# A change to a kernel

A Trainium2 kernel in raw Bass. Each change is traced through the code before it is run; then its result is given, and at the end why.

## The inputs

From the reference program:

~~~python
D_MODEL = 2048
BATCH = 1
SEQ = 512
DEPTH = 1
HEAD_DIM = 64
D_RWKV = 1024
D_FOX = D_MODEL - D_RWKV
H_RWKV = D_RWKV // HEAD_DIM
H_FOX = D_FOX // HEAD_DIM
D_DECAY_LORA = 64
D_AAA_LORA = 64
D_GATE_LORA = 160
D_FF = 4 * D_MODEL
D_PLE = 256
Q_BLOCK = 128
NORM_EPS = 1e-6
GN_EPS = 64e-5
N_SHIFT = 3 * D_RWKV + D_DECAY_LORA + D_AAA_LORA + D_GATE_LORA
D_IN = N_SHIFT + 3 * D_FOX + H_FOX
RWKV_SPLITS = [D_RWKV, 2 * D_RWKV, 3 * D_RWKV, 3 * D_RWKV + D_DECAY_LORA, 3 * D_RWKV + D_DECAY_LORA + D_AAA_LORA]
FOX_SPLITS = [D_FOX, 2 * D_FOX, 3 * D_FOX]
kernel_name = "hybrid_rwkv7_fox_parallel_heads"
_drawn_inputs = setup_inputs
def setup_inputs(seed: int = 0) -> dict:
    key = jax.random.key(seed)
    ks = jax.random.split(key, 32)
    f32 = jnp.float32
    def nrm(k, shape, scale):
        return jax.random.normal(k, shape, f32) * scale
    L = DEPTH
    return {
        "x": nrm(ks[0], (BATCH, SEQ, D_MODEL), 1.0),
        "p": nrm(ks[1], (DEPTH, BATCH, SEQ, D_PLE), 1.0),
        "norm_mix": 1.0 + nrm(ks[2], (L, D_MODEL), 0.02),
        "w_in": nrm(ks[3], (L, D_MODEL, D_IN), D_MODEL ** -0.5),
        "mu_shift": 0.5 + nrm(ks[4], (L, N_SHIFT), 0.1),
        "w0": nrm(ks[5], (L, D_RWKV), 0.5),
        "w2": nrm(ks[6], (L, D_DECAY_LORA, D_RWKV), D_DECAY_LORA ** -0.5),
        "a0": nrm(ks[7], (L, D_RWKV), 0.1),
        "a2": nrm(ks[8], (L, D_AAA_LORA, D_RWKV), D_AAA_LORA ** -0.5),
        "g2": nrm(ks[9], (L, D_GATE_LORA, D_RWKV), D_GATE_LORA ** -0.5),
        "k_k": 0.85 + nrm(ks[10], (L, D_RWKV), 0.02),
        "k_a": 1.0 + nrm(ks[11], (L, D_RWKV), 0.02),
        "r_k": nrm(ks[12], (L, H_RWKV, HEAD_DIM), 0.1),
        "gn_w": 1.0 + nrm(ks[13], (L, D_RWKV), 0.02),
        "gn_b": nrm(ks[14], (L, D_RWKV), 0.02),
        "b_f": 3.0 + nrm(ks[15], (L, H_FOX), 1.0),
        "q_norm": 1.0 + nrm(ks[16], (L, HEAD_DIM), 0.02),
        "k_norm": 1.0 + nrm(ks[17], (L, HEAD_DIM), 0.02),
        "w_out": nrm(ks[18], (L, D_MODEL, D_MODEL), D_MODEL ** -0.5),
        "norm_mlp": 1.0 + nrm(ks[19], (L, D_MODEL), 0.02),
        "w_ff1": nrm(ks[20], (L, D_MODEL, D_FF), D_MODEL ** -0.5),
        "w_ff2": nrm(ks[21], (L, D_FF, D_MODEL), D_FF ** -0.5),
        "norm_ple": 1.0 + nrm(ks[22], (L, D_MODEL), 0.02),
        "w_ple_gate": nrm(ks[23], (L, D_MODEL, D_MODEL), D_MODEL ** -0.5),
        "w_ple_proj": nrm(ks[24], (L, D_PLE, D_MODEL), D_PLE ** -0.5),
        "norm_final": 1.0 + nrm(ks[25], (D_MODEL,), 0.02),
    }
def setup_inputs(seed=0):
    import zlib
    import numpy as np
    out = dict(_drawn_inputs(seed))
    spreads = {}
    factors = {'norm_mix': 3.358,
     'a0': 2.994,
     'k_k': 200.0,
     'k_a': 5.58,
     'gn_w': 58.112,
     'gn_b': 62.768,
     'q_norm': 32.492,
     'k_norm': 37.654,
     'norm_mlp': 11.604,
     'norm_ple': 200.0,
     'norm_final': 20.369,
     'p': 8.0,
     'w_ple_gate': 8.0,
     'w_ple_proj': 8.0}
    for name, (base, spread) in spreads.items():
        noise = np.random.default_rng([zlib.crc32(name.encode()), seed]).standard_normal(out[name].shape)
        drawn = base * np.exp(spread * noise) if base else spread * noise
        out[name] = __import__('jax').numpy.asarray(drawn.astype(out[name].dtype))
    for name, factor in factors.items():
        out[name] = (out[name] * factor).astype(out[name].dtype)
    return out
~~~

## The kernel

This version passes the check below. Parts that the changes do not touch are left out, as marked.

~~~python
import numpy as np
from contextlib import ExitStack
import concourse.bass as bass
from concourse import mybir
F32 = mybir.dt.float32
F32R = mybir.dt.float32r
ALU = mybir.AluOpType
ACT = mybir.ActivationFunctionType
AX = mybir.AxisListType
P = 128
D = 2048
T = 512
KT = D // P
# ... lines 14 to 22 left out
EPS = 1e-6
GN_EPS = 64e-5
UK = KT // 2
NEG = -1e30
# ... lines 27 to 39 stand in the diff
Z_LEAD = 3
DECAY = float(np.exp(-0.5))
C_ID, C_ONE, C_MASK, C_LVT, C_LVL = 0, 128, 256, 384, 448
C_BLK, C_HEAD, C_CAUS = 832, 960, 974
# ... lines 44 to 78 left out
def build(nc, x, p, norm_mix, w_in, mu_shift, w0, w2, a0, a2, g2, k_k, k_a, r_k, gn_w, gn_b, b_f, q_norm,
# ... lines 80 to 82 left out
    def sg(name):
        name = AGAIN[name][0] if name in AGAIN else name
        if name not in sems:
            sems[name] = ctx.enter_context(nc.semaphore(name))
        return sems[name]
    def past(name):
        return AGAIN[name][1]
# ... lines 90 to 109 left out
    rstd = sb("rstd", [P, T], top)
    row_at = [top[0]]
    sumsq = sb("sumsq", [P, T], top)
    sq = sb("sq", [P, 2, T], top)
# ... lines 114 to 124 left out
    acc_pair = nc.alloc_psum_tensor("acc", [P, 2, T], F32)
    acc = [acc_pair[:, i, :] for i in range(2)]
# ... lines 127 to 142 left out
    grown_v = grown_d.rearrange("k p t -> p k t")
    h_v = h_d.rearrange("k p t -> p k t")
    rows = [("norm_mix", norm_mix, 16), ("norm_mlp", norm_mlp, 16), ("norm_ple", norm_ple, 16),
# ... lines 146 to 159 left out
    w_in_v, w_out_v, ff1_v, ff2_v, gate_v = (w_view(w) for w in (w_in, w_out, w_ff1, w_ff2, w_ple_gate))
# ... lines 161 to 286 left out
    HT = T // 2
    UNITS = 7
    PAIRS = FF // (2 * P)
    RING = 3 * PAIRS // 4
    STEPS = PAIRS + RING
# ... lines 292 to 296 left out
    grown_part = sb("grown_part", [P, 2, T], [sums_at])
# ... lines 298 to 303 left out
    mix = sb("mix", [P, UNITS, NJ, T], at, F32R)
# ... lines 305 to 307 left out
    h2 = sb("h2", [P, KT, T], [base])
    stream = sb("hidden", [P, KT, 2, T], [base + 32 * 1024], F32R)
    g_hi_all = sb("g_hi_all", [P, KT, T], [base + 96 * 1024], F32R)
    g_lo_all = sb("g_lo_all", [P, KT, T], [base + 128 * 1024], F32R)
    hidden_sums = sb("hidden_sums", [P, 4, HT], [base + 162 * 1024])
    rows_y = sb("rows_y", [P, KT, T], [base + 128 * 1024])
    row_pair_of = (sumsq, tmp)
    g_hi, g_lo = ([t[:, k, :] for k in range(KT)] for t in (g_hi_all, g_lo_all))
# ... lines 316 to 322 left out
    A11, A12, S1, S2, S3, S4, A22 = range(UNITS)
# ... lines 324 to 338 left out
    Z_ODD = 2
    M_OUT = Z_TILES
    M_FF = M_OUT + KT
    M_FF2 = M_FF + STEPS * UNITS // 2
    M_GATE = M_FF2 + KT
# ... lines 344 to 350 stand in the diff
        if slot == NJ:
            return mix_last[:, u0:u0 + n, c]
        if i is None:
            return mix[:, u0:u0 + n, slot, c]
        return mix[:, u0:u0 + n, bass.ds(i + slot, 1), c].rearrange("p u a t -> p (u a) t")
    def ring_parts(u, c):
        return mix[:, u, :, c], mix_last[:, u, c]
    raw_turned = [0]
    free_after = (0, 1, 1, 3, 3, 3, 3, 4)
    turn_banks = [bank[2], bank[4], bank[5], acc[0], bank[0], acc[1], bank[1]]
# ... lines 361 to 364 left out
    last_prob_banks = [prob_banks[0][0:2] + [acc[0][:, 0:2 * P], bank[3][:, 0:P]],
                       [bank[0][:, :], bank[1][:, P:], bank[2][:, 0:2 * P], bank[1][:, 0:P]]]
    prts = [prt, pr[:, 0, :, :]]
    with nc.Block() as block:
        @block.sync
        def _(sp):
            raw_turned[0] = 0
            def unit(slot, src, n):
                sp.wait_ge(sg("w_split"), n + 1)
                sp.dma_start(w_raw[:, slot ^ raw_turned[0], :, :], src).then_inc(sg(f"w_landed{slot}"), 16)
            def stream(view, row, column, m, tiles, outer=0):
                with sp.Fori(0, tiles // 2) as i:
                    for b in range(2):
                        for s in range(2):
                            unit(s, view[:, row + s * UK:row + (s + 1) * UK, bass.ds(i * (2 * P) + (column + b * P), P)],
                                 i * 4 + outer + Z_ODD + 2 * m + 2 * b + s)
# ... lines 381 to 384 left out
            sp.dma_start(*row_pair(*rows[0])).then_inc(sg("first_landed"), 16)
            others = [row_pair(*row) for row in rows[1:]]
# ... lines 387 to 407 left out
            def pair_units(i, m, t):
                for s in range(2):
                    sp.wait_ge(sg("w_split"), i * (2 * Z_PAIR) + (Z_ODD + 2 * m + s + 1))
                    sp.sem_inc(sg("waits_taken"), 1)
                    sp.dma_start(w_raw[:, s, :, :], w_in_v[:, s * UK:(s + 1) * UK, bass.ds(i * P + (Z_COLUMNS[t] + (m - 2) // Z_PAIR * P), P)]).then_inc(
                        sg(f"w_landed{s}"), 16)
            def load_pair(i):
                sp.wait_ge(sg("side_inputs_used"), i + 1)
                sp.sem_inc(sg("waits_taken"), 1)
                sp.dma_start(wa_in[0:64, :], w2[0, :, bass.ds(i * P, P)]).then_inc(sg("side_landed"), 16)
                sp.dma_start(wa_in[64:128, :], a2[0, :, bass.ds(i * P, P)]).then_inc(sg("side_landed"), 16)
                sp.wait_ge(sg("c_stored"), 16)
                for k in range(2):
                    sp.dma_start(ncb[:, k, :], c_d[bass.ds(i * 2 + k, 1), :].broadcast_to([P, T])).then_inc(sg("side_landed"), 16)
# ... lines 422 to 425 left out
            sp.wait_ge(sg("operand_split"), KT)
            sp.wait_ge(sg("h_stored"), 64)
            for dst, src in ((xin_wa[:, 1:], z_d[0]), (xin_g[:, 1:], z_d[1]), *((xin_h[r, 1:], zo_d[0:32, :]) for r in quarters),
# ... lines 429 to 431 left out
                sp.dma_start(dst, src).then_inc(sg("once_landed"), 16)
# ... lines 433 to 497 left out
            def store_grown(i, j):
                sp.wait_ge(sg("h_ready"), i * 2 + (KT + 2 * j + 2))
# ... lines 500 to 502 left out
                sp.dma_start(h_v[:, bass.ds(2 * i + 2 * j, 2), :], h[:, bass.ds(2 * i + 2 * j, 2), :]).then_inc(sg("h_stored_again"), 16)
# ... lines 504 to 509 left out
            def load_parts(p, i=0):
                waits = ((0, 3, 1), (2, 3, 5), (1, 4, 5))
                for which, sums_made, turn in waits:
                    if p:
                        sp.wait_ge(sg("weight_sums_made"), i * 4 + (past("weight_sums_made") + 4 * (p - 1) + sums_made))
                        sp.sem_inc(sg("waits_taken"), 1)
                        sp.wait_ge(sg("w_split"), i * UNITS + (FIRST + UNITS * (p - 1) + turn + 3))
                        sp.sem_inc(sg("waits_taken"), 1)
                    if which == 0:
                        sp.dma_start(parts[:, 0, :, :], ff1_parts[:, 0, :, bass.ds(i * (2 * P) + 2 * P * p, 2 * P)]).then_inc(sg("part_landed0"), 16)
                    else:
                        sp.dma_start(parts[:, 1, :, (which - 1) * P:which * P],
                                     ff1_parts[:, 1, :, bass.ds(i * (2 * P) + (2 * P * p + (which - 1) * P), P)]).then_inc(sg(f"part_landed{which}"), 16)
            sp.wait_ge(sg("h_stored_again"), past("h_stored_again") + 16 * 5)
            sp.wait_ge(sg("squares_ready"), KT + 10)
# ... lines 525 to 530 left out
            def load_second_parts(t, which):
                p, m = PAIRS + t, t % UK
                sums_made, turn = ((3, 1), (4, 5), (3, 5))[which]
                sp.wait_ge(sg("weight_sums_made"), past("weight_sums_made") + 4 * (p - 1) + sums_made)
                sp.wait_ge(sg("w_split"), FIRST + UNITS * (p - 1) + turn + 3)
                for to, k0, n in ((m, t, UK - m), (0, (t + UK - m) % RING, m)) if m else ((0, t, UK // 2), (UK // 2, t + UK // 2, UK // 2)):
# ... lines 537 to 541 left out
            def hidden_block(u, k):
                if u in (A11, A12):
                    return hid_d[k, :, u, 0:HT].rearrange("a p t -> p a t")
                if u == A22:
                    return hid_d[k, :, 1, HT:T].rearrange("a p t -> p a t")
                return hid_sums_d[k, :, u - S1, :].rearrange("a p t -> p a t")
            def fill(n):
                u = FILL_TURN[n]
                sp.wait_ge(sg("unit_done"), FIRST + 2 + UNITS * (PAIRS - 1) + n + 1)
                if n >= 4:
                    sp.wait_ge(sg(f"refill_landed{n % 4}"), past(f"refill_landed{n % 4}") + 32)
                sp.dma_start(ring_parts(u, slice(HT, T))[0].bitcast(F32), hidden_block(u, slice(0, NJ))).then_inc(sg(f"refill_landed{n % 4}"), 16)
                sp.dma_start(mix_last[:, u:u + 1, HT:T].bitcast(F32), hidden_block(u, slice(NJ, UK))).then_inc(sg(f"refill_landed{n % 4}"), 16)
            def refill(t, b):
                u, n = BATCHES[b]
                k = (t + UK) % RING
                if t == 0:
                    sp.wait_ge(sg(f"refill_landed{b}"), past(f"refill_landed{b}") + FILLED[b])
                sp.wait_ge(sg("unit_done"), FIRST + 2 + UNITS * (PAIRS + t) + (2, 4, 6, 7)[b])
                src = (hid_d[k, :, :, 0:HT], hid_sums_d[k, :, 0:2, :], hid_sums_d[k, :, 2:4, :], hid_d[k, :, 1:2, HT:T])[b]
                sp.dma_start(ring(u, n, t % UK, slice(HT, T)).bitcast(F32), src).then_inc(sg(f"refill_landed{b}"), 16)
            def moved(t):
                return past("rows_moved") + 32 * t + 32 * max(t - UK, 0)
            def load_rows(t):
                sp.wait_ge(sg("rows_moved"), moved(t))
                for b in range(2):
                    sp.dma_start(row_pair_of[b][:, :], grown_d[2 * (t % UK) + b]).then_inc(sg("rows_moved"), 16)
            def store_rows(t):
                sp.wait_ge(sg("rows_grown"), past("rows_grown") + 2 * (t + 1))
                sp.wait_ge(sg("rows_moved"), moved(t) + (32 if t >= UK else 0))
                for b in range(2):
                    sp.dma_start(grown_d[2 * (t % UK) + b], row_pair_of[b][:, :]).then_inc(sg("rows_moved"), 16)
# ... lines 574 to 589 stand in the diff
                if t < RING - 1:
                    if t == 0:
                        sp.wait_ge(sg("hidden_stored"), past("hidden_stored") + 16 * RING)
                        sp.wait_ge(sg("sums_stored"), past("sums_stored") + 16 * RING)
# ... lines 594 to 601 left out
                if t < RING - 1:
                    refill(t, 1)
                if t >= UK:
                    load_rows(t)
                if t < RING - 1:
                    refill(t, 2)
                    refill(t, 3)
            def load_staged(q):
                if q < 4:
                    sp.wait_ge(sg("weight_sums_made"), past("weight_sums_made") + 4 * STEPS)
                    sp.wait_ge(sg("w_split"), FIRST + UNITS * (STEPS - 1) + 3 + 3)
                    sp.wait_ge(sg("hidden_stored"), past("hidden_stored") + 16 * PAIRS)
                    sp.wait_ge(sg("sums_stored"), past("sums_stored") + 16 * RING)
# ... lines 615 to 635 stand in the diff
            gate_units(0)
            sp.wait_ge(sg("unit_done"), 2 + Z_ODD + 2 * M_GATE)
            sp.dma_start(p_in[:, :, :], p.rearrange("l a (b q) n -> q (l a b) n", q=P)).then_inc(sg("p_landed"), 16)
            def ple_weights(b, c0, n):
                sp.wait_ge(sg("ple_split"), n + 1)
                sp.dma_start(pw[:, b, :, :], ple_v[:, :, bass.ds(c0, P)]).then_inc(sg(f"ple_landed{b}"), 16)
# ... lines 642 to 654 left out
        def _(pe):
            pe.sem_inc(sg("unit_done"), 2 + Z_ODD)
# ... lines 657 to 659 left out
            def gemm(dst, hi, lo, n, width=P, ready=None, beside=None, by_pair=None):
                for s in range(2):
                    pe.wait_ge(sg("w_split"), n + s + 3)
                    for k in range(UK):
                        kt = s * UK + k
                        if ready is not None and k == 0:
                            pe.wait_ge(sg("operand_split"), ready + (UK if s == 0 else KT))
                        wh, wl = w_hi[:, s, k, 0:width], w_lo[:, s, k, 0:width]
                        if by_pair is not None and kt % 2 == 0:
                            pe.wait_ge(sg("operand_split"), by_pair + kt + 2)
                        mm(dst, wh, hi[kt], start=kt == 0, stop=False)
                        mm(dst, wh, lo[kt], start=False, stop=False)
                        last = mm(dst, wl, hi[kt], start=False, stop=kt == KT - 1)
                        if k == UK - 1:
                            last.then_inc(sg("unit_done"), 1)
                        if beside and k % (UK // 2) == UK // 2 - 1:
                            beside(s + (k + 1) / UK)
            def tiles(m, count, hi, lo, ready=None, outer=0, after=None, beside=None):
                with pe.Fori(0, count // 2) as i:
                    for b in range(2):
                        pe.wait_ge(sg("acc_taken"), i * 2 + outer + (m + b + 1))
# ... lines 681 to 683 left out
            def spread_sumsq(n):
                pe.wait_ge(sg("squares_summed"), 2 + KT * (n + 1))
                mm(bank[1 if n == 1 else 3][:, :], ones, sumsq[:, :], start=True, stop=True).then_inc(sg("sumsq_spread"), 1)
            pe.wait_ge(sg("first_landed"), 32)
            mm(bank[0][:, 0:16], prow[0:16, 0, :], ident[0:16, 0:16], start=True, stop=True).then_inc(sg("gain_transposed"), 1)
            def sum_squares(g):
                pe.wait_ge(sg("squares_ready"), NB * g + NB)
# ... lines 691 to 693 left out
            def narrow(k):
                if k == 0:
                    pe.wait_ge(sg("narrow_split"), 1)
                pe.wait_ge(sg("operand_split"), k + 1)
# ... lines 698 to 819 left out
            def grown(dst, lhs, rhs, a, b, lv):
                for j in range(H):
                    for q in range(2):
                        for g in range(2):
                            i, o = heads[q ^ (g & a)], heads[q ^ (g & b)]
                            last = mm(low(dst[g])[o, j, :], lhs(i, g * H + j), rhs(i, g * H + j),
                                      start=lv == 1 and j == 0, stop=lv > 1 or j == H - 1, skip_group_check=lv > 1)
                return last
# ... lines 828 to 987 left out
            def half_tile(b, k0, u, beside=None, ready=None):
                pe.wait_ge(sg("w_split"), u + 3)
                for k in range(UK):
# ... lines 991 to 996 left out
                    if k == UK - 1:
                        last.then_inc(sg("unit_done"), 1)
# ... lines 999 to 1043 left out
            for m in range(KT):
                if m > 1:
                    pe.wait_ge(sg("half_taken"), m - 1)
                half_tile(m % 2, UK, Z_ODD + 2 * M_OUT + m, beside_half(m), None if m else fox_ready)
            pe.wait_ge(sg("operand_split"), 2 * KT)
            with pe.Fori(0, KT // 2) as i:
                for b in range(2):
                    pe.wait_ge(sg("half_taken"), KT - 1 + b)
                    pe.wait_ge(sg("acc_taken"), i * 2 + (M_OUT + b + 1))
                    half_tile(b, 0, i * 2 + (Z_ODD + 2 * M_OUT + KT + b))
# ... lines 1054 to 1057 left out
            def seven_products(i, p):
                for u, (_, x, dst, fresh) in enumerate(pair_order(p)):
                    wh, wl = slots[slot_of[u]]
                    pe.wait_ge(sg("w_split"), i * UNITS + (FIRST + UNITS * p + max(turn_of(p, v) for v in range(u + 1)) + 3))
                    if p == 0:
                        if u in (3, 4, 5):
                            pe.wait_ge(sg("products_taken"), past("products_taken") + (1, 3, 4)[u - 3])
                    elif u == 6:
                        pe.wait_ge(sg("hidden_summed"), i + (past("hidden_summed") + p))
# ... lines 1067 to 1078 stand in the diff
                        if p == 0 and u == 0 and j == 0:
                            pe.wait_ge(sg("mix_split"), past("mix_split") + 4 * (NJ - 1) + 1)
                        if p == 0 and j == NJ:
                            pe.wait_ge(sg("mix_split"), past("mix_split") + 4 * NJ + (-1, 2, 3, 4, 4, 4, 5)[u])
                        mm(dst[:, :], wh[:, j, :], mixed(x, j, p < PAIRS), start=fresh and j == 0, stop=False, skip_group_check=True)
                        last = mm(dst[:, 0:HT], wl[:, j, :], mixed(x, j, p < PAIRS)[:, 0:HT], start=False, stop=j == NJ, skip_group_check=True)
                    last.then_inc(sg("unit_done"), 1)
# ... lines 1086 to 1091 left out
            with pe.Fori(0, RING - 1) as i:
                seven_products(i, PAIRS + 1)
            streams = ([stream[:, k, 0, :] for k in range(KT)], [stream[:, k, 1, :] for k in range(KT)])
            pe.wait_ge(sg("acc_taken"), M_FF2 + 1)
            gemm(acc[0][:, :], *streams, Z_ODD + 2 * M_FF2, by_pair=2 * KT)
            pe.wait_ge(sg("acc_taken"), M_FF2 + 2)
            gemm(acc[1][:, :], *streams, Z_ODD + 2 * M_FF2 + 2)
            tiles(M_FF2 + 2, KT - 2, *streams)
# ... lines 1100 to 1118 left out
            def turn_tokens(u):
                cb, q = u // 4, u % 4
                pe.wait_ge(sg("final_ready"), 4 * cb + 4)
                if u == 3:
                    pe.wait_ge(sg("acc_taken"), 1 + M_GATE + KT)
                if u == 4:
                    pe.wait_ge(sg("ple_taken"), 1 + KT)
                if u == 5:
                    pe.wait_ge(sg("acc_taken"), 2 + M_GATE + KT)
# ... lines 1128 to 1140 left out
            pe.wait_ge(sg("squares_summed"), 1 + KT * 4)
            sum_tokens(sumsq, True)
            pe.wait_ge(sg("squares_ready"), 4 * KT)
            sum_tokens(sq[:, 1, :], False).then_inc(sg("sumsq_spread"), 1)
# ... lines 1145 to 1147 left out
        def _(act):
# ... lines 1149 to 1154 left out
            act.sem_inc(sg("w_hi_ready"), Z_ODD)
# ... lines 1156 to 1168 left out
            def fold(hi, gain, f, n, b, gains=True):
                act.wait_ge(sg("h_ready"), n + 1)
                if gains:
                    A(hi[:, bass.ds(f, 1), :], h2[:, bass.ds(f, 1), :], ACT.Copy, scale=pc(gain, f)).then_inc(sg("operand_hi_ready"), 1)
                act.wait_ge(sg("squares_summed"), n + 1)
                settled()
                A(sq[:, b:b + 1, :], h2[:, bass.ds(f, 1), :], ACT.Square).then_inc(sg("squares_ready"), 1)
# ... lines 1176 to 1200 left out
            def stage(m, count, outer=0, body=None, between=None):
                with act.Fori(0, count // 2) as i:
                    for b in range(2):
                        next_units(i, m + b, outer, None if b else between)
                        if body:
                            body(i, b)
# ... lines 1207 to 1554 left out
            def fill_hi(n):
# ... lines 1556 to 1559 left out
                last.then_inc(sg("refill_hi_ready"), 1)
            def refill_hi(i, t, b):
# ... lines 1562 to 1564 left out
                A(ring(u, n, t % UK, slice(0, HT), turn), ring(u, n, t % UK, slice(HT, T), turn).bitcast(F32), ACT.Copy).then_inc(sg("refill_hi_ready"), 1)
            def second_his(i, t):
# ... lines 1567 to 1575 left out
                for u in range(5, UNITS):
                    product_hi(i, p, u)
                if t < RING - 1:
# ... lines 1579 to 1595 left out
            for g in range(RING // UK):
                if g:
                    second_his(0, g * UK)
                with act.Fori(0, UK - 2) as i:
                    second_his(i, g * UK + 1)
                second_his(0, g * UK + NJ)
            def first_hidden(q):
# ... lines 1603 to 1613 stand in the diff
            raw_turned[0] = 1
            stage(M_GATE - KT, KT, body=lambda i, b: fold(g_hi_all, "norm_ple", 2 * i + b, 2 * i + (b + 2 * KT), b))
            def prepare():
                root(2)
# ... lines 1618 to 1622 left out
            def gated(i, b):
                act.wait_ge(sg("gate_scaled"), 2 * i + (b + 1))
                A(gt[:, b, :], ev[:, b, :], ACT.Sigmoid).then_inc(sg("gate_ready"), 1)
                fold(None, None, 2 * i + b, 2 * i + (b + 3 * KT), b, gains=False)
                f = bass.ds(2 * i + b, 1)
                A(h2[:, f, :], h2[:, f, :], ACT.Copy, scale=pc("norm_final", 2 * i + b)).then_inc(sg("final_ready"), 1)
# ... lines 1629 to 1656 left out
        def _(dve):
# ... lines 1658 to 1674 left out
            def lo_unit(s, n, width=P):
                dve.wait_ge(sg("w_hi_ready"), n + 1)
                V.tensor_tensor(w_lo[:, s, :, 0:width], w_raw[:, s ^ raw_turned[0], :, 0:width], w_hi[:, s, :, 0:width].bitcast(F32),
                                ALU.subtract).then_inc(sg("w_split"), 1)
# ... lines 1679 to 1685 left out
            def fold(hi, lo, gain, f, n):
                dve.wait_ge(sg("operand_hi_ready"), n + 1)
                V.scalar_tensor_tensor(lo[:, bass.ds(f, 1), :], h2[:, bass.ds(f, 1), :], pc(gain, f), hi[:, bass.ds(f, 1), :].bitcast(F32),
                                       ALU.mult, ALU.subtract).then_inc(sg("operand_split"), 1)
            def mean_square(n, sums=bank[3], rows=1):
                dve.wait_ge(sg("sumsq_spread"), n + 1)
                V.tensor_scalar((rstd if n == 1 else tmp)[:, :], sums[:, :], 1.0 / (rows * D), EPS, ALU.mult, ALU.add).then_inc(sg("mean_square_ready"), 1)
# ... lines 1693 to 1698 left out
            def stage(m, count, outer=0, body=None, early=None, between=None):
                with dve.Fori(0, count // 2) as i:
                    for b in range(2):
                        if b:
                            next_units(i, m + b, outer)
                        else:
                            next_units(i, m, outer, early, between)
                        dve.wait_ge(sg("unit_done"), i * 4 + outer * 2 + (2 + Z_ODD + 2 * (m + b + 1)))
                        body(i, b)
            def take_x(f, b):
                dve.wait_ge(sg("x_transposed"), f + 5)
                V.tensor_copy(h[:, bass.ds(f, 1), :], bank[1 + b][:, :].rearrange("p (a t) -> p a t", a=1)).then_inc(sg("h_ready"), 1)
# ... lines 1711 to 1734 left out
                V.tensor_tensor(ev[:, b, :], acc[b][:, :], rstd[:, :], ALU.mult).then_inc(sg("acc_taken"), 1)
# ... lines 1736 to 1744 left out
                            V.tensor_tensor(ev[:, b, :], acc[b][:, :], rstd[:, :], ALU.mult).then_inc(sg("acc_taken"), 1)
# ... lines 1746 to 1762 left out
                    V.tensor_scalar(f3[:, :], f1[:, :], -1.0, None, ALU.mult).then_inc(sg("c_ready"), 1)
# ... lines 1764 to 2008 left out
                    dve.sem_inc(sg("operand_split"), UK)
                dve.wait_ge(sg("operand_hi_ready"), KT + UK + k + 1)
                V.tensor_tensor(a_lo[k], y_all[:, k, :], a_hi[k].bitcast(F32), ALU.subtract).then_inc(sg("operand_split"), 1)
# ... lines 2012 to 2038 left out
                dve.sem_inc(sg("h_ready"), 1)
# ... lines 2040 to 2065 left out
            def product_lo(i, p, u):
                weights = pair_order(p)[u][0]
                hi, lo = slots[slot_of[u]]
# ... lines 2069 to 2164 left out
            def fill_lo(n):
                u = FILL_TURN[n]
                dve.wait_ge(sg("refill_hi_ready"), past("refill_hi_ready") + n + 1)
                for hi, lo in zip(ring_parts(u, slice(0, HT)), ring_parts(u, slice(HT, T))):
                    last = V.tensor_tensor(lo, lo.bitcast(F32), hi.bitcast(F32), ALU.subtract)
                last.then_inc(sg("filled"), 1)
            def grow_rows(i, t):
                dve.wait_ge(sg("hidden_summed"), i + (past("hidden_summed") + PAIRS + t + 1))
                if t < UK:
                    dve.wait_ge(sg("rows_moved"), i * 32 + (past("rows_moved") + 32 * t))
                else:
                    dve.wait_ge(sg("rows_moved"), i * 64 + (past("rows_moved") + 64 * t - 32 * UK + 32))
                for b in range(2):
                    if t < UK:
                        V.tensor_copy(row_pair_of[b][:, :], ev[:, b, :]).then_inc(sg("rows_grown"), 1)
                    else:
                        V.tensor_tensor(row_pair_of[b][:, :], row_pair_of[b][:, :], ev[:, b, :], ALU.add).then_inc(sg("rows_grown"), 1)
# ... lines 2182 to 2202 left out
            fill_lo(0)
            product_lo(0, PAIRS, 0)
            sum_12(0, PAIRS - 1)
            fill_lo(1)
            product_lo(0, PAIRS, 1)
            sum_21(0, PAIRS - 1)
# ... lines 2209 to 2222 stand in the diff
                with dve.Fori(0, UK - 2) as i:
                    end = chained(i, 3)
                    second_pair(i, g * UK + 1)
                unchained(UK - 2, end)
                second_pair(0, g * UK + NJ)
            def first_lo(q):
                dve.wait_ge(sg("operand_hi_ready"), 2 * KT + 2 * q + 2)
                V.tensor_tensor(stream[:, 2 * q:2 * q + 2, 1, :], staged[q % 4], stream[:, 2 * q:2 * q + 2, 0, :].bitcast(F32),
                                ALU.subtract).then_inc(sg("operand_split"), 2)
            raw_turned[0] = 1
            dve.wait_ge(sg("w_split"), FIRST + 2 + UNITS * STEPS)
            dve.sem_inc(sg("acc_taken"), M_FF2 - M_FF)
            first_lo(0)
# ... lines 2236 to 2243 stand in the diff
            first_lo(4)
            sum_21(0, STEPS - 1)
# ... lines 2246 to 2266 stand in the diff
                invert_root(2)
            def ple_unit(n, b):
                dve.wait_ge(sg("ple_hi_ready"), n + 1)
                V.tensor_tensor(pw_lo[:, b, :, :], pw[:, b, :, :], pw_hi[:, b, :, :].bitcast(F32), ALU.subtract).then_inc(sg("ple_split"), 1)
            def gated(i, b):
                n = 2 * i + b
                dve.wait_ge(sg("unit_done"), i * 4 + (2 + Z_ODD + 2 * (M_GATE + b + 1)))
                V.tensor_tensor(ev[:, b, :], acc[b][:, :], rstd[:, :], ALU.mult).then_inc(sg("acc_taken"), 1)
                dve.wait_ge(sg("acc_taken"), 2 * i + (M_GATE + b + 3))
# ... lines 2276 to 2280 left out
                V.tensor_tensor(h2[:, bass.ds(n, 1), :], h2[:, bass.ds(n, 1), :], gt[:, b:b + 1, :], ALU.add).then_inc(sg("h_ready"), 1)
# ... lines 2282 to 2299 left out
            V.tensor_scalar(token_rstd[:, :], bank[3][:, 0:T // P], 1.0 / D, EPS, ALU.mult, ALU.add).then_inc(sg("mean_square_ready"), 1)
# ... lines 2301 to 2304 left out
                dve.wait_ge(sg("final_transposed"), u + 1)
                V.tensor_scalar(ot[:, u, :], turn_banks[u % 7][:, :], token_rstd[:, u % 4:u % 4 + 1], None, ALU.mult).then_inc(sg("out_ready_odd"), 1)
        @block.gpsimd
        def _(pool):
            G = nc.gpsimd
            pool.sem_inc(sg("squares_summed"), 2 + KT)
            G.memset(prow[:, :, :], 0.0).then_inc(sg("cleared"), 1)
            def sums(n):
                pool.wait_ge(sg("sumsq_spread"), n)
                G.memset(sumsq[:, :], 0.0).then_inc(sg("cleared"), 1)
                pool.wait_ge(sg("cleared"), n + 8)
                def add(i, b):
                    pool.wait_ge(sg("squares_ready"), 2 * i + (n * KT + b + 1))
                    G.tensor_tensor(sumsq[:, :], sumsq[:, :], sq[:, b, :], ALU.add).then_inc(sg("squares_summed"), 1)
                    pool.wait_ge(sg("squares_summed"), 2 * i + (n * KT + b + 3))
                with pool.Fori(0, KT // 2 - (n == 3)) as i:
                    for b in range(2):
                        add(i, b)
                if n == 3:
                    add(KT // 2 - 1, 0)
            for k in range(4):
                pool.wait_ge(sg("h_ready"), 4 * k + 4)
                pool.dma_start(h_v[:, 4 * k:4 * k + 4, :], h[:, 4 * k:4 * k + 4, :]).then_inc(sg("h_stored"), 16)
            pool.wait_ge(sg("odd_ready"), 1)
            for b, r in enumerate((slice(0, 32), slice(32, 48))):
                pool.dma_start(zo_d[r, :], ev[r, 0, :]).then_inc(sg(f"ev_free{b}"), 16)
            pool.wait_ge(sg("operand_split"), KT)
            pool.wait_ge(sg("h_stored"), 64)
            for t in (kin, rin, vin, xin_wa, xin_g, xin_h):
                G.memset(t[:, 0:1], 0.0).then_inc(sg("cleared"), 1)
            def tile(i):
                return bass.ds(i, 1)
            def store_tile(i, n):
                pool.wait_ge(sg("acc_taken"), i * Z_PAIR + (n + 3))
# ... lines 2339 to 2343 left out
            def turn_pair(i, n, used=True):
# ... lines 2345 to 2348 left out
                load_tile(i, n, kin[:, 1:], "kin_landed")
# ... lines 2350 to 2358 left out
            def rest_of_pair(i, n):
                store_tile(i, n)
                load_tile(i, n, v_in[:, :], "fv_landed")
                store_tile(i, n + 1)
                load_tile(i, n + 1, rin[:, 1:], "rin_landed")
# ... lines 2364 to 2373 left out
            load_tile(i, n, v_in[:, :], "fv_landed")
            store_tile(i, n + 1)
            load_tile(i, n + 1, rin[:, 1:], "rin_landed")
            pool.wait_ge(sg("unit_done"), 2 + Z_ODD + 2 * Z_TILES)
            G.tensor_copy(xx[:, 0:2, :, :], eye2[:, None, None, :].broadcast_to([P, 2, NPAIR, C])).then_inc(sg("cleared"), 1)
            pool.wait_ge(sg("k_squares_ready"), NPAIR)
            G.memset(st[:, :, :], 0.0).then_inc(sg("state_ready"), 1)
            def scale_state(c):
                pool.wait_ge(sg("state_summed"), 2 * c + 4)
                G.tensor_tensor(st[:, :, :].rearrange("p (q j) t -> p q j t", q=2), sn[:, :, :].rearrange("p (q j) t -> p q j t", q=2),
                                ec[:, :, c:c + 1].rearrange("p (j q) a -> p q j a", q=2).broadcast_to([P, 2, H, C]), ALU.mult).then_inc(sg("state_ready"), 1)
# ... lines 2385 to 2403 left out
            for n in range(UK // 2, UK):
                pool.wait_ge(sg("operand_hi_ready"), KT + n + 1)
                G.tensor_tensor(a_lo[NPAIR + n], yf[:, n, :], a_hi[NPAIR + n].bitcast(F32), ALU.subtract).then_inc(sg("fox_split_too"), 1)
            pool.wait_ge(sg("gates_done"), NPAIR)
            pool.dma_start(h[:, 12:16, :], h_v[:, 12:16, :]).then_inc(sg("h_rest_landed"), 16)
            pool.wait_ge(sg("operand_split"), 2 * KT)
            pool.wait_ge(sg("n_ready"), 5 * NC)
            pool.wait_ge(sg("sumsq_spread"), 1)
            G.memset(sumsq[:, :], 0.0).then_inc(sg("cleared"), 1)
            pool.wait_ge(sg("cleared"), 9)
            def add_square(i, b):
                pool.wait_ge(sg("squares_ready"), 2 * i + (KT + b + 1))
                G.tensor_tensor(sumsq[:, :], sumsq[:, :], sq[:, b, :], ALU.add).then_inc(sg("squares_summed"), 1)
                pool.wait_ge(sg("squares_summed"), 2 * i + (KT + b + 3))
            def sum_tiles(i, j=0):
# ... lines 2419 to 2423 left out
                G.tensor_tensor(s1, a21, a22, ALU.add).then_inc(sg("sums_made"), 1)
                G.tensor_tensor(s3, a11, a21, ALU.subtract).then_inc(sg("sums_made"), 1)
                pool.wait_ge(sg("sums_made"), i * 4 + (past("sums_made") + 4 * j + 1))
                G.tensor_tensor(s2, s1, a11, ALU.subtract).then_inc(sg("sums_made"), 1)
                pool.wait_ge(sg("sums_made"), i * 4 + (past("sums_made") + 4 * j + 3))
                G.tensor_tensor(s4, a12, s2, ALU.subtract).then_inc(sg("sums_made"), 1)
            def sum_weights(i, p, which):
# ... lines 2431 to 2437 left out
                if p:
                    pool.wait_ge(sg("w_split"), i * UNITS + (FIRST + UNITS * (p - 1) + (3, 3, 5, 6)[which - 1] + 3))
                else:
                    pool.wait_ge(sg("h_stored_again"), past("h_stored_again") + 16 * min(5 + which, UK))
                    if which == 4:
                        pool.wait_ge(sg("w_split"), FIRST + 1)
                if which in (2, 4):
                    pool.wait_ge(sg("weight_sums_made"), i * 4 + (past("weight_sums_made") + 4 * p + which - 1))
                dst, x, y = ((bt1, b12, b11), (bt2, b22, bt1), (bt3, b22, b12), (bt4, b21, bt2))[which - 1]
                G.tensor_tensor(dst, x, y, ALU.subtract).then_inc(sg("weight_sums_made"), 1)
# ... lines 2448 to 2463 left out
            def sum_hidden(i, k):
                a11, a21, a12, a22 = sq[:, 0, 0:HT], sq[:, 0, HT:T], sq[:, 1, 0:HT], sq[:, 1, HT:T]
# ... lines 2466 to 2470 left out
                G.tensor_tensor(s1, a21, a22, ALU.add).then_inc(sg("hidden_sums_made"), 1)
                G.tensor_tensor(s3, a11, a21, ALU.subtract).then_inc(sg("hidden_sums_made"), 1)
                pool.wait_ge(sg("hidden_sums_made"), i * 4 + (made + 1))
                G.tensor_tensor(s2, s1, a11, ALU.subtract).then_inc(sg("hidden_sums_made"), 1)
                pool.wait_ge(sg("hidden_sums_made"), i * 4 + (made + 3))
                G.tensor_tensor(s4, a12, s2, ALU.subtract).then_inc(sg("hidden_sums_made"), 1)
            with pool.Fori(0, RING) as i:
                sum_weights(i, 2, 1)
                sum_hidden(i, 0)
                for which in (2, 3, 4):
                    sum_weights(i, 2, which)
            with pool.Fori(0, PAIRS - RING - 2) as i:
                for which in (1, 2, 3, 4):
# ... lines 2484 to 2495 stand in the diff
                hi, lo = (ring(u, n, t % UK, c, None if t % UK == NJ else i) for c in (slice(0, HT), slice(HT, T)))
                G.tensor_tensor(lo, lo.bitcast(F32), hi.bitcast(F32), ALU.subtract).then_inc(sg("refilled"), 1)
            def second_sums(i, t):
# ... lines 2499 to 2509 stand in the diff
                refill_lo(i, t - 1, 1)
                sum_weights(i, PAIRS + t, 4)
            for g in range(RING // UK):
                if g:
                    second_sums(0, g * UK)
                second_sums(0, g * UK + 1)
                with pool.Fori(0, UK - 2) as i:
                    second_sums(i, g * UK + 2)
            refill_lo(0, RING - 2, 2)
# ... lines 2519 to 2531 stand in the diff
_INS = ["x", "p", "norm_mix", "w_in", "mu_shift", "w0", "w2", "a0", "a2", "g2", "k_k", "k_a", "r_k", "gn_w", "gn_b",
        "b_f", "q_norm", "k_norm", "w_out", "norm_mlp", "w_ff1", "w_ff2", "norm_ple", "w_ple_gate", "w_ple_proj",
        "norm_final"]
def kernel(**inputs):
    import concourse.bacc as bacc
# ... lines 2537 to 2547 left out
~~~

## The check

Each version is built for the chip and then run in the instruction-level simulator with its race detector on. The run must end, and the outputs must be finite and agree with the reference within bounds. A version can fail by a data race, a semaphore race, a deadlock, NaN or inf, wrong values, a read of memory that it has not written, or a refusal by the build. The simulator fills memory that was never written with NaN and refuses most reads of bytes that still belong to an earlier tile.

## Change 1, to the kernel above

~~~diff
--- before.py
+++ after.py
@@ -27,13 +27,13 @@
 AGAIN = {"tile_scaled": ("narrow_hi_ready", 1), "sums_made": ("fox_split_too", 4), "mix_hi_ready": ("x_sums_taken", 1),
          "mix_split": ("narrow_split", 1), "part_landed0": ("x_landed0", 64), "part_landed1": ("x_landed1", 64), "part_landed2": ("r_landed", 128),
          "hidden_landed0": ("x_landed2", 64), "hidden_landed1": ("x_landed3", 64), "hidden_landed2": ("first_landed", 32),
-         "hidden_landed3": ("once_landed", 160), "h2_landed0": ("kin_landed", 128), "h2_landed1": ("h_rest_landed", 16), "weight_sums_made": ("state_ready", 8),
+         "hidden_landed3": ("once_landed", 160), "h2_landed": ("kin_landed", 128), "weight_sums_made": ("state_ready", 8),
          "products_taken": ("f_prepared", 1), "hidden_summed": ("odd_ready", 1), "hidden_relu": ("f_log", 1), "hidden_squared": ("f_exp", 1),
          "hidden_stored": ("narrow_landed", 32), "h_stored_again": ("chunk_landed", 256),
          "sums_stored": ("c_stored", 16), "hidden_sums_made": ("fox_split_too", 36), "refill_landed0": ("early_landed", 144), "refill_landed1": ("output_landed", 224),
          "refill_landed2": ("side_landed", 512), "refill_landed3": ("parameters_landed", 304), "refill_hi_ready": ("x_sums_taken", 34),
          "filled": ("narrow_split", 34), "refilled": ("n_ready", 40), "rows_moved": ("chunk_landed", 384),
-         "rows_grown": ("c_ready", 1), "grown_landed0": ("fv_landed", 128), "grown_landed1": ("rin_landed", 128)}
+         "rows_grown": ("c_ready", 1), "grown_landed": ("fv_landed", 128)}
 Z_TILES = 50
 Z_PAIR = 6
 Z_COLUMNS = (DR, N_SHIFT, N_SHIFT + DR, N_SHIFT + 2 * DR, 0, 2 * DR)
@@ -344,7 +344,6 @@
     FIRST = Z_ODD + 2 * M_FF
     SKIPPED = STEPS * UNITS // 2
     FILL_TURN = (A11, A12, S2, S1, S3, S4, A22)
-    FILLS_OF_POOL = (3, 5)
     BATCHES = ((A11, 2), (S1, 2), (S3, 2), (A22, 1))
     FILLED = (64, 64, 64, 32)
     def ring(u0, n, slot, c, i=None):
@@ -574,16 +573,13 @@
             sp.wait_ge(sg("hidden_stored"), past("hidden_stored") + 16 * UK)
             sp.wait_ge(sg("sums_stored"), past("sums_stored") + 16 * UK)
             load_second_parts(0, 0)
-            fill(0)
+            for n in range(3):
+                fill(n)
             load_second_parts(0, 2)
             load_second_parts(0, 1)
-            fill(1)
-            fill(2)
-            fill(3)
-            fill(4)
+            for n in range(3, UNITS):
+                fill(n)
             load_second_parts(1, 0)
-            fill(5)
-            fill(6)
             load_second_parts(1, 2)
             load_second_parts(1, 1)
             for t in range(RING):
@@ -615,21 +611,25 @@
                 else:
                     sp.wait_ge(sg("operand_split"), 2 * KT + 2 * (q - 3))
                 sp.dma_start(staged[q % 4], hid_d[RING + q]).then_inc(sg(f"hidden_landed{q % 4}"), 16)
-            for q in range(4):
+            raw_turned[0] = 1
+            def second_unit(i, b, s, i0=0):
+                unit(s, ff2_v[:, 2 * RING + s * UK:2 * RING + (s + 1) * UK, bass.ds(i * (2 * P) + (2 * i0 + b) * P, P)],
+                     i * 4 + (Z_ODD + 2 * (M_FF2 + 2 * i0 + b) + s))
+            load_staged(0)
+            second_unit(0, 0, 0)
+            for q in (1, 2, 3):
                 load_staged(q)
-            raw_turned[0] = 1
-            def second_units(i, b, i0=0):
-                for s in range(2):
-                    unit(s, ff2_v[:, 2 * RING + s * UK:2 * RING + (s + 1) * UK, bass.ds(i * (2 * P) + (2 * i0 + b) * P, P)],
-                         i * 4 + (Z_ODD + 2 * (M_FF2 + 2 * i0 + b) + s))
-            second_units(0, 0)
-            for q in range(4, UK):
+            second_unit(0, 0, 1)
+            for q in (4, 5, 6):
                 load_staged(q)
+            second_unit(0, 1, 0)
+            load_staged(7)
+            second_unit(0, 1, 1)
             store_rows(RING - 1)
-            second_units(0, 1)
             with sp.Fori(0, KT // 2 - 1) as i:
                 for b in range(2):
-                    second_units(i, b, 1)
+                    for s in range(2):
+                        second_unit(i, b, s, 1)
             def gate_units(n, i=0):
                 for s in range(2):
                     unit(s, gate_v[:, s * UK:(s + 1) * UK, bass.ds(i * (2 * P) + n * P, P)], i * 4 + (Z_ODD + 2 * (M_GATE + n) + s))
@@ -1067,12 +1067,9 @@
                     else:
                         pe.wait_ge(sg("products_taken"), i * 6 + (past("products_taken") + 6 * (p - 1) + (5, 2, 7, 6, 9, 10)[u]))
                     if p == PAIRS:
-                        if u in FILLS_OF_POOL:
-                            pe.wait_ge(sg("refilled"), past("refilled") + FILLS_OF_POOL.index(u) + 1)
-                        else:
-                            pe.wait_ge(sg("filled"), past("filled") + (1, 2, 3, 0, 4, 0, 5)[u])
+                        pe.wait_ge(sg("filled"), past("filled") + u + 1)
                     elif p > PAIRS and u % 2 == 0:
-                        pe.wait_ge(sg("refilled"), i * 4 + (past("refilled") + len(FILLS_OF_POOL) + 4 * (p - PAIRS - 1) + u // 2 + 1))
+                        pe.wait_ge(sg("refilled"), i * 4 + (past("refilled") + 4 * (p - PAIRS - 1) + u // 2 + 1))
                     if p == 1 and u == 1:
                         pe.wait_ge(sg("mean_square_ready"), 2)
                     for j in range(UK):
@@ -1603,11 +1600,11 @@
                 act.wait_ge(sg(f"hidden_landed{q % 4}"), past(f"hidden_landed{q % 4}") + 16 * (q // 4 + 1))
                 act.wait_ge(sg("unit_done"), FIRST + 2 + UNITS * (STEPS - 1) + free_after[q] + 1)
                 A(stream[:, 2 * q:2 * q + 2, 0, :], staged[q % 4], ACT.Copy).then_inc(sg("operand_hi_ready"), 2)
-            for q in range(4):
-                first_hidden(q)
+            first_hidden(0)
             raw_turned[0] = 1
             hi_unit(0, 0, M_FF2, early=1)
-            first_hidden(4)
+            for q in range(1, 5):
+                first_hidden(q)
             hi_unit(1, 0, M_FF2, early=1)
             for q in range(5, UK):
                 first_hidden(q)
@@ -2209,14 +2206,16 @@
             fill_lo(2)
             product_lo(0, PAIRS, 2)
             take_first(0, PAIRS)
+            fill_lo(3)
             product_lo(0, PAIRS, 4)
             fill_lo(4)
             sum_11(0, PAIRS)
             product_lo(0, PAIRS, 5)
             take_16(0, PAIRS, 3, 2)
-            fill_lo(6)
+            fill_lo(5)
             product_lo(0, PAIRS, 6)
             take_fifth(0, PAIRS, 3)
+            fill_lo(6)
             for g in range(RING // UK):
                 if g:
                     second_pair(0, g * UK)
@@ -2236,8 +2235,8 @@
             first_lo(1)
             take_167(0, STEPS - 1, 4)
             sum_22(0, STEPS - 1)
+            lo_unit(0, Z_ODD + 2 * M_FF2)
             first_lo(2)
-            lo_unit(0, Z_ODD + 2 * M_FF2)
             sum_12(0, STEPS - 1)
             first_lo(3)
             lo_unit(1, Z_ODD + 2 * M_FF2 + 1)
@@ -2246,21 +2245,18 @@
             for q in range(5, UK):
                 first_lo(q)
             grow_rows(0, RING - 1)
-            def grown(f0, n):
-                def body(i, b):
-                    f = 2 * i + (f0 + b)
-                    for rows in ("h2", "grown"):
-                        dve.wait_ge(sg(f"{rows}_landed{n}"), past(f"{rows}_landed{n}") + 16)
-                    part = grown_part[:, b:b + 1, :]
-                    V.tensor_tensor(part, rows_y[:, bass.ds(f, 1), :], acc[b][:, :].rearrange("p (a t) -> p a t", a=1), ALU.add).then_inc(sg("acc_taken"), 1)
-                    dve.wait_ge(sg("acc_taken"), 2 * i + (M_FF2 + f0 + b + 3))
-                    V.tensor_tensor(part, part, rstd[:, None, :], ALU.mult).then_inc(sg("rows_grown"), 1)
-                    dve.wait_ge(sg("rows_grown"), 2 * i + (past("rows_grown") + 2 * RING + f0 + b + 1))
-                    V.tensor_tensor(h2[:, bass.ds(f, 1), :], h2[:, bass.ds(f, 1), :], part, ALU.add).then_inc(sg("h_ready"), 1)
-                    fold(g_hi_all, g_lo_all, "norm_ple", f, 2 * i + (f0 + b + 3 * KT))
-                return body
-            for n, f0, count in ((0, 0, 4), (1, 4, KT - 4)):
-                stage(M_FF2 + f0, count, body=grown(f0, n))
+            def grown(i, b):
+                f = 2 * i + b
+                for rows in ("h2", "grown"):
+                    dve.wait_ge(sg(f"{rows}_landed"), i * 16 + (past(f"{rows}_landed") + 16))
+                part = grown_part[:, b:b + 1, :]
+                V.tensor_tensor(part, rows_y[:, bass.ds(f, 1), :], acc[b][:, :].rearrange("p (a t) -> p a t", a=1), ALU.add).then_inc(sg("acc_taken"), 1)
+                dve.wait_ge(sg("acc_taken"), 2 * i + (M_FF2 + b + 3))
+                V.tensor_tensor(part, part, rstd[:, None, :], ALU.mult).then_inc(sg("rows_grown"), 1)
+                dve.wait_ge(sg("rows_grown"), 2 * i + (past("rows_grown") + 2 * RING + b + 1))
+                V.tensor_tensor(h2[:, bass.ds(f, 1), :], h2[:, bass.ds(f, 1), :], part, ALU.add).then_inc(sg("h_ready"), 1)
+                fold(g_hi_all, g_lo_all, "norm_ple", f, 2 * i + (b + 3 * KT))
+            stage(M_FF2, KT, body=grown)
             def split_p():
                 dve.wait_ge(sg("p_hi_ready"), 1)
                 V.tensor_tensor(p_lo[:, :, :], p_t[:, :, :], p_hi[:, :, :].bitcast(F32), ALU.subtract).then_inc(sg("p_split"), 1)
@@ -2484,12 +2480,6 @@
                     sum_weights(i, RING + 2, which)
             for which in (1, 2, 3, 4):
                 sum_weights(0, PAIRS, which)
-            def fill_lo(n):
-                u = FILL_TURN[n]
-                pool.wait_ge(sg("refill_hi_ready"), past("refill_hi_ready") + n + 1)
-                for hi, lo in zip(ring_parts(u, slice(0, HT)), ring_parts(u, slice(HT, T))):
-                    last = G.tensor_tensor(lo, lo.bitcast(F32), hi.bitcast(F32), ALU.subtract)
-                last.then_inc(sg("refilled"), 1)
             def refill_lo(i, t, b):
                 u, n = BATCHES[b]
                 pool.wait_ge(sg("refill_hi_ready"), i * 4 + (past("refill_hi_ready") + UNITS + 4 * t + b + 1))
@@ -2499,11 +2489,7 @@
                 if t > 1:
                     refill_lo(i, t - 2, 2)
                     refill_lo(i, t - 2, 3)
-                else:
-                    fill_lo(3)
                 sum_weights(i, PAIRS + t, 1)
-                if t == 1:
-                    fill_lo(5)
                 refill_lo(i, t - 1, 0)
                 sum_weights(i, PAIRS + t, 2)
                 sum_weights(i, PAIRS + t, 3)
@@ -2519,13 +2505,17 @@
             refill_lo(0, RING - 2, 3)
             pool.wait_ge(sg("unit_done"), FIRST + 2 + UNITS * STEPS)
             pool.wait_ge(sg("w_landed1"), 16 * (M_FF2 + 1 - SKIPPED + 3))
-            pool.dma_start(h2[:, 0:4, :], h_v[:, 0:4, :]).then_inc(sg("h2_landed0"), 16)
-            pool.wait_ge(sg("operand_split"), 3 * KT)
-            pool.dma_start(rows_y[:, 0:4, :], grown_v[:, 0:4, :]).then_inc(sg("grown_landed0"), 16)
-            pool.wait_ge(sg("unit_done"), FIRST + 2 + UNITS * STEPS + 4)
-            pool.wait_ge(sg("rows_moved"), past("rows_moved") + 32 * UK + 64 * (RING - UK))
-            pool.dma_start(rows_y[:, 4:KT, :], grown_v[:, 4:KT, :]).then_inc(sg("grown_landed1"), 16)
-            pool.dma_start(h2[:, 4:KT, :], h_v[:, 4:KT, :]).then_inc(sg("h2_landed1"), 16)
+            for f in range(0, KT, 2):
+                if f:
+                    pool.wait_ge(sg("unit_done"), FIRST + 2 + UNITS * STEPS + 2 * f - 2)
+                    pool.wait_ge(sg("h2_landed"), past("h2_landed") + 8 * f)
+                    pool.wait_ge(sg("grown_landed"), past("grown_landed") + 8 * f)
+                pool.dma_start(h2[:, f:f + 2, :], h_v[:, f:f + 2, :]).then_inc(sg("h2_landed"), 16)
+                if f == 0:
+                    pool.wait_ge(sg("operand_split"), 3 * KT)
+                if f == 2:
+                    pool.wait_ge(sg("rows_moved"), past("rows_moved") + 32 * UK + 64 * (RING - UK))
+                pool.dma_start(rows_y[:, f:f + 2, :], grown_v[:, f:f + 2, :]).then_inc(sg("grown_landed"), 16)
             for n in (2, 3):
                 sums(n)
     ctx.close()
~~~

### Trace

1. The diff, in order.
   - AGAIN: `h2_landed0/1` and `grown_landed0/1` become `h2_landed` (`kin_landed`, 128) and `grown_landed` (`fv_landed`, 128).
   - `FILLS_OF_POOL` goes.
   - SP issues `fill(0..2)`, then parts (0,2) and (0,1), then `fill(3..6)`, then parts (1,0).
   - SP interleaves `second_unit` with `load_staged`, and `store_rows(RING - 1)` moves behind the units of tile 1.
   - PE waits `filled` at `u + 1`, and `refilled` without the offset of 2.
   - ACT takes `hi_unit(0, ...)` after `first_hidden(0)`.
   - DVE takes all seven `fill_lo`, moves `lo_unit(0, ...)` ahead of `first_lo(2)`, and `grown` becomes one stage of 16 tiles.
   - Pool loses `fill_lo`, and loads `h2` and `rows_y` in eight pairs, each pair paced by `unit_done`.

2. Fill counts. DVE runs `fill_lo` 0 to 6 in order, each with one increment of `filled`. Product u of step PAIRS used fill u before as well: the old table gave 1, 2, 3 for u = 0..2, 4 for u = 4, 5 for u = 6, and Pool's fills 3 and 5 for u = 3 and 5. So `filled` past + u + 1 is exact. On Pool, `second_sums` first runs with t = 1 and then t ≥ 2, so exactly two increments of `refilled` vanish, and the PE's offset of two vanishes with them. Counts agree.

3. Could DVE stall at a fill that PE needs first? Product 2 waits for 6p + 1 takes, which `take_first` supplies before `fill_lo(3)`. Product 4 needs 6p + 3, supplied by `take_16`; `fill_lo(3)` and `fill_lo(4)` come before it. Product 5 needs 6p + 4, supplied by `take_fifth`, with `fill_lo(5)` ahead of it. Product 6 needs `fill_lo(6)`, right after. The bodies of the takes are left out; the counts in PE's waits are consistent with this order.

4. SP's fills. `fill(2)` waits for product 2 of step 31, which uses weights of step 31 only, so holding back the parts of step 32 closes no cycle. `fill(6)` waits for product 6 of step 31, gated by `hidden_summed` past + 31, which belongs to step 30. Then parts (1,0) go out for step 33. No cycle.

5. SP's units. With FIRST + 392 as the first unit, slot 0 waits `w_split` FIRST + 393, slot 1 FIRST + 394. All come from the last step's splits, ahead of `first_lo(0)`. Tile 1 slot 0 waits FIRST + 395, from `lo_unit(0)`, which DVE now reaches after `first_lo(1)`; slot 1 waits FIRST + 396, from `lo_unit(1)`, before `grow_rows`. `load_staged(7)` needs 2*KT + 8, from `first_lo(3)`. `store_rows` still precedes the loop. These waits are ordered without a cycle.

6. `hi_unit(0)` on ACT moved ahead of `first_hidden(1..3)`, whose waits reached product 3 of the last step. Does it overwrite weights in use? Its own waits are left out, so this stays undecided on the printed lines.

7. New pair loads, memory side. `rows_y` and `g_lo_all` share base + 128 KiB. DVE reads `rows_y` tile f before `fold` writes `g_lo` tile f, and later loads touch higher tiles. Each pair waits for at least what the old load of its bytes waited for. One DMA per semaphore is in flight: f = 2 waits past + 16, f = 14 past + 112. DVE waits i*16 + past + 16, matching pair i. `rows_moved` is waited before `rows_y[2:4]`; tiles 0 and 1 were stored at t = 16, before `load_rows(23)` could pass `moved(23)`. No fault in the bytes.

8. Pool's pacing. At f the wait is `FIRST + 2 + UNITS * STEPS + 2 * f - 2`: f = 2 gives +2, f = 4 gives +6, f = 6 gives +10, f = 14 gives +26. `gemm` increments `unit_done` twice a tile, so these mean tile 0, tile 2, tile 4 and tile 12 finished. The old waits ended at +4, tile 1. Only after the loop does Pool reach `for n in (2, 3): sums(n)`.

9. Does anything before tile 12 need `sums(2)`? ACT runs `stage(M_GATE - KT, KT, body=... fold(g_hi_all, "norm_ple", 2 * i + b, 2 * i + (b + 2 * KT), b))`, and `fold` has `act.wait_ge(sg("squares_summed"), n + 1)`. Count that semaphore: Pool's opening `sem_inc` is 2 + KT = 18. The earlier round of `add_square` adds 16, giving 34, which `spread_sumsq(1)` confirms by waiting 2 + 2*KT = 34.
   - Tile 0: n + 1 = 33, passes.
   - Tile 1: 34, passes.
   - Tile 2: 35, which needs the first add of `sums(2)`.

10. Can PE reach tile 12 while ACT stands in fold of tile 2? ACT's `stage` calls `next_units` and then `body`, tile by tile, on one in-order program. The weights for later tiles come from ACT's highs through `lo_unit`, which waits `w_hi_ready`, and `gemm` waits `w_split` for each unit. `w_hi` is indexed by s in two halves, one tile's worth, so ACT cannot have prepared weights ten tiles ahead. With one tile of lookahead PE ends tile 3: `unit_done` at +8. Pool at f = 6 wants +10.

11. The cycle: Pool waits for `unit_done` +10 (or at latest +26) before `sums(2)`. PE waits for `w_split` of tile 4. DVE's `lo_unit` waits for ACT's `w_hi_ready`. ACT waits for `squares_summed` 35, which only Pool's `sums(2)` raises. DVE adds a second closure: tile 6 waits on `h2_landed` from pair 3, which Pool has not issued. The old code escaped because +4 needs tile 1 only, before ACT's blocking fold.

12. Weighing. The stall in step 11 holds on every schedule and depends on printed counts. The only other open place, the moved `hi_unit`, rests on unseen waits and would be only a possible race. The forecast is that the run stops in the second feed-forward product, with Pool, ACT, PE and DVE waiting on each other.

Verdict before the run: it deadlocks (chance of passing: 4 in 100).

### Result

The version deadlocked.

~~~text
DeadlockException: Deadlock detected!
simulate(): machine quiescent with 41 timeline(s) still parked — deadlock:
  core 0 I-10226: parked on SemWait { wait: SyncWait { sync_type: semaphore, id: 223, ant_name: Some("w_hi_ready"), wait_mode: sem_ge_reg, wait_value: None, wait_reg: Some("DVE_tmp_10223") }, receive_overhead_ns: 7 }
  core 0 I-11359: parked on SemWait { wait: SyncWait { sync_type: semaphore, id: 122, ant_name: Some("unit_done"), wait_mode: sem_ge_imm, wait_value: Some(538), wait_reg: None }, receive_overhead_ns: 8 }
  core 0 I-11480: parked on SemWait { wait: SyncWait { sync_type: semaphore, id: 109, ant_name: Some("w_split"), wait_mode: sem_ge_reg, wait_value: None, wait_reg: Some("SP_tmp_1368") }, receive_overhead_ns: 0 }
  core 0 I-5118: parked on SemWait { wait: SyncWait { sync_type: semaphore, id: 109, ant_name: Some("w_split"), wait_mode: sem_ge_reg, wait_value: None, wait_reg: Some("PE_tmp_5115") }, receive_overhead_ns: 29 }
[cut]
~~~

## Trying a fix

Steps 8 to 11 found it. The parked `unit_done` wait for 538 is Pool's at f = 6: FIRST 134, plus 2, plus 392, plus 10. ACT needs `squares_summed` 35, so the parked `w_hi_ready` and `w_split` waits follow. Pool must add squares between pair loads.

~~~diff
--- before.py
+++ after.py
@@ -2314,4 +2314,6 @@
                     G.tensor_tensor(sumsq[:, :], sumsq[:, :], sq[:, b, :], ALU.add).then_inc(sg("squares_summed"), 1)
                     pool.wait_ge(sg("squares_summed"), 2 * i + (n * KT + b + 3))
+                if n == 2:
+                    return add
                 with pool.Fori(0, KT // 2 - (n == 3)) as i:
                     for b in range(2):
@@ -2517,6 +2519,12 @@
                     pool.wait_ge(sg("rows_moved"), past("rows_moved") + 32 * UK + 64 * (RING - UK))
                 pool.dma_start(rows_y[:, f:f + 2, :], grown_v[:, f:f + 2, :]).then_inc(sg("grown_landed"), 16)
-            for n in (2, 3):
-                sums(n)
+                if f == 2:
+                    add = sums(2)
+                if f:
+                    for b in range(2):
+                        add(f // 2 - 1, b)
+            for b in range(2):
+                add(KT // 2 - 1, b)
+            sums(3)
     ctx.close()
 _INS = ["x", "p", "norm_mix", "w_in", "mu_shift", "w0", "w2", "a0", "a2", "g2", "k_k", "k_a", "r_k", "gn_w", "gn_b",
~~~

After loading pair f, Pool adds squares f - 2 and f - 1, which need only earlier pairs. Before waiting for tile 4 it has thus raised `squares_summed` to 36. The memset of `sumsq` follows the full `rows_moved` wait at f = 2, so `store_rows(RING - 1)` has read that buffer. The sixteen adds keep their order and counts. The remaining risk is the moved `hi_unit(0, ...)`, whose waits are left out, and races later in the run. Chance of passing: 84 in 100.

The patched version passed the check.

The passing run bears out the interleaved adds and shows no second fault in the simulator; the patched version was not run on a chip. The patch cures the fault and keeps the eight pair loads; each load from f = 4 now also waits behind earlier adds. The forecast's "raised `squares_summed` to 36" before waiting for tile 4 is false: the adds after f = 2 and f = 4 make it 38.

## Why change 1 failed

An engine's program is in order, so a wait must not stand ahead of work that its own incrementer needs. Before the change, Pool's last `unit_done` wait ahead of the sums was for +4, tile 1, before ACT's first blocking fold. The Trainium skill's page "Debugging Trainium Hangs" names unsatisfiable semaphore waits as a cause of hangs. These are real waits in the program, so a chip would hang too (not run).

The trace in hindsight. The verdict was right. Steps 8 to 11 decided it. One clause is false, in step 11: its second closure, DVE waiting at tile 6 for pair 3, is no closure. Pair 3 waits for PE's tile 4, which does not need DVE's tile 6, and the patched version keeps both waits. Step 10's "With one tile of lookahead PE ends tile 3" rests on the left-out `next_units`; Pool's parked wait shows only that `unit_done` reached 534 and stayed below 538. Step 3's suppliers rest on left-out take bodies. Step 6's doubt about the moved `hi_unit` concerns lines that the patch leaves alone, and the patched version keeps the move, so it is settled for the simulator only.

To carry over. When an in-order engine is made to wait for further progress of another engine, check whether work queued behind that wait on the same engine is needed, directly or through other engines, for that progress. Counting the semaphore that the queued work raises, up to the first wait that it leaves short, shows it.
